# A change to a kernel

A Trainium2 kernel in raw Bass. Each change is traced through the code before it is run; then its result is given, and at the end why.

## The inputs

From the reference program:

~~~python
D_MODEL = 1024
BATCH = 1
SEQ = 256
DEPTH = 1
N_MEM = 256
EPS = 1e-5
NEG = -1e30
BIG = 1e30
N_HEADS_A = 8
N_KV_A = 2
HG_A = N_HEADS_A // N_KV_A
DH_A = 64
CMP_BLOCK = 32
CMP_STRIDE = 16
SUB_PER_CMP = CMP_BLOCK // CMP_STRIDE
SLC_BLOCK = 64
SUB_PER_SLC = SLC_BLOCK // CMP_STRIDE
N_SEL = 16
WINDOW = 512
PHI_HIDDEN = 128
Q_BLOCK = 64
N_HEADS_B = 4
DH_B = 128
CONV_K = 4
CHUNK = 64
NSA_Q = N_HEADS_A * DH_A
NSA_KV = N_KV_A * DH_A
NSA_GATES = 3 * N_HEADS_A
M_INNER = N_HEADS_B * DH_B
IN_COLS = NSA_Q + 6 * NSA_KV + NSA_GATES + 2 * M_INNER + 2 * N_HEADS_B + 2 * D_MODEL
N_HEADS_X = 4
DH_X = D_MODEL // N_HEADS_X
N_EXPERTS = 32
TOP_K = 4
D_FF = D_MODEL
SWIGLU_LIMIT = 7.0
SWIGLU_ALPHA = 1.702
MOE_BLOCK = 256
kernel_name = 'hybrid_nsa_mlstm_moe_block'
~~~

The reference program's inputs, by name, type and shape:

~~~text
x: float32 [1, 256, 1024]
mem: float32 [1, 256, 1024]
g_mix: float32 [1, 1024]
w_in: float32 [1, 1024, 4384]
pe_cmp_k: float32 [1, 32, 64]
pe_cmp_v: float32 [1, 32, 64]
w_phi1_k: float32 [1, 2048, 128]
w_phi2_k: float32 [1, 128, 64]
w_phi1_v: float32 [1, 2048, 128]
w_phi2_v: float32 [1, 128, 64]
w_conv: float32 [1, 4, 512]
b_conv: float32 [1, 512]
w_q_m: float32 [1, 4, 128, 128]
w_k_m: float32 [1, 4, 128, 128]
w_v_m: float32 [1, 4, 128, 128]
b_i: float32 [1, 4]
b_f: float32 [1, 4]
mh_gain: float32 [1, 512]
skip_m: float32 [1, 512]
w_up_a: float32 [1, 512, 1024]
w_up_b: float32 [1, 512, 1024]
w_o_mix: float32 [1, 1024, 1024]
g_x: float32 [1, 1024]
g_mem: float32 [1, 1024]
w_q_x: float32 [1, 1024, 1024]
w_k_x: float32 [1, 1024, 1024]
w_v_x: float32 [1, 1024, 1024]
w_o_x: float32 [1, 1024, 1024]
g_ffn: float32 [1, 1024]
w_router: float32 [1, 1024, 32]
b_router: float32 [1, 32]
w_gu: float32 [1, 32, 1024, 2048]
b_gu: float32 [1, 32, 2048]
w_down: float32 [1, 32, 1024, 1024]
b_down: float32 [1, 32, 1024]
g_final: float32 [1024]
~~~

## The kernel

This version passes the check below. Parts that the changes do not touch are left out, as marked.

~~~python
from contextlib import ExitStack
import concourse.bass as bass
from concourse import mybir
F32 = mybir.dt.float32
I32 = mybir.dt.int32
ALU = mybir.AluOpType
ACT = mybir.ActivationFunctionType
AX = mybir.AxisListType
P = 128
T = 256
TT = T // P
D = 1024
C = D // P
# ... lines 14 to 22 left out
NE, TOPK = 32, 4
SLOTS = 64
MORE = T // SLOTS - 1
# ... lines 26 to 36 left out
R_MIX, R_X, R_MEM, R_FFN, R_BC, R_WC, R_GAIN, R_SKIP, R_PEK, R_PEV = 0, 8, 16, 24, 32, 36, 52, 56, 64, 96
SLOT_N = 6
SLOT_W = 4096
PIECES = ["q", "kcvs", "kwg", "xm", "phi", "op", "ga0", "ga1", "gb0", "gb1",
# ... lines 41 to 46 left out
EXPERT_PIECES = ["gu0", "gu1", "gu2", "gu3", "dn0", "dn1"]
# ... lines 48 to 51 left out
HELD = (1, 6, 7, 4)
# ... lines 53 to 61 left out
def group_order():
    g = ["gmix", "tm0", "tm1", "tm2", "tm3", "rb", "q0", "q1", "vec", "kcvc", "ksvs", "kwvw", "nw", "xm0", "gn", "if", "xm1",
         "cmpA", "cmpB", "op0", "cmpT", "op1", "cmp2", "te0", "te1", "te2", "te3", "mt", "csA", "csB"]
    for h in range(HA + 1):
        if h >= 1:
            g += [f"ta{h - 1}", f"tb{h - 1}"]
        if h == 1:
            g += ["pc"]
        if h < HA:
            if h % 2 == 0:
                g += [f"sc{h + m}_{t}" for t in range(TT) for m in range(2)]
            g += product_names(2 * h)
        if h == 1:
            g += ["mv0", "mv1", "mq0", "mq1", "mq2", "mq3"]
        if 3 <= h <= 6:
            g += [f"mn{h - 3}"]
        if 2 <= h <= 5:
            g += [f"mb{h - 2}", f"ms{h - 2}"]
        if h == HA:
            g += product_names(2 * HA) + ["ty0", "ty1"]
        if h >= 2 and h % 2 == 0:
            g += [f"pv{h // 2 - 1}"]
        if h < HA:
            g += product_names(2 * h + 1)
    for n in range(4):
        g += [f"ub{n}", f"ua{n}"]
    g += [f"omP{n}" for n in SEVEN] + ["tx0", "tx1", "tx2", "tx3"]
    g += [f"qxP{n}" for n in QUERY] + ["sx0", "sx1", "sx2", "sx3", "pt0"]
    for h in range(1, HX):
        g += [f"pt{h}", f"ox{h - 1}"]
    g += [f"ox{HX - 1}"]
# ... lines 93 to 99 stand in the diff
    first, last = order.index("sc0_0"), order.index("ub0")
    held = {f"{w}P{n}" for w in WIDE for n in HELD}
    pairs, turn = [], 0
    for i, name in enumerate(order):
        if name in held:
            pairs.append((name, BANKS - 3))
            continue
        if first <= i < last and name[:2] == "sc" and int(name[2]) % 2:
            pairs.append((name, BANKS - 2 + int(name[4])))
            continue
        n = BANKS - 3 if first <= i < last else BANKS
        if name == "qxP1":
            query_bank = turn % n
# ... lines 113 to 115 left out
        elif name in ("qxP2", "qxP3", "qxP5") and turn % n == query_bank:
            turn += 1
        pairs.append((name, turn % n))
        turn += 1
    for name, b in pairs + ROUTING:
# ... lines 121 to 123 left out
AT = placed_groups()
YB = 0
GBK, UBK, XBK, ZBK = 4, 5, 6, 7
def program(nc, A, out):
    ctx = ExitStack()
    with ctx:
        def sb(name, shape, dt=F32):
            return ctx.enter_context(nc.sbuf_tensor(name, shape, dt))
        def sem(name):
            return ctx.enter_context(nc.semaphore(name))
        ps = ctx.enter_context(nc.psum_tensor("ps", [P, BANKS, 512], F32))
        ring = sb("ring", [P, SLOT_N, SLOT_W])
# ... lines 136 to 165 left out
        ident = sb("ident", [P, P])
        ones = sb("ones", [P, T])
# ... lines 168 to 200 left out
        gain2 = small(C)
        x_tok = r_x[:].rearrange("p (t d) -> p t d", t=TT)
# ... lines 203 to 207 left out
        hT = r_hT.rearrange("p (c t) -> p c t", c=C)
        memT = r_memT[:].rearrange("p (c t) -> p c t", c=C)
        oxT = memT
# ... lines 211 to 235 left out
        wr = r_gb[:, 352:352 + C * NE].rearrange("p (c e) -> p c e", c=C)
# ... lines 237 to 244 left out
        lg = r_gb[:, 0:64].rearrange("p (t e) -> p t e", t=TT)
        lgm = r_gb[:, 64:128].rearrange("p (t e) -> p t e", t=TT)
        top = r_gb[:, 128:144].rearrange("p (t e) -> p t e", t=TT)
        mask = r_gb[:, 144:208].rearrange("p (t e) -> p t e", t=TT)
        gexp = r_gb[:, 208:272].rearrange("p (t e) -> p t e", t=TT)
        gate = r_gb[:, 272:336].rearrange("p (t e) -> p t e", t=TT)
        gsum = r_gb[:, 336:340]
# ... lines 252 to 254 left out
        cnt = r_gb[0:NE, 864:865]
# ... lines 256 to 258 left out
        rank = r_gb[0:NE, 928:928 + MORE]
# ... lines 260 to 266 left out
        lge = r_gb[:, 1608:1672].rearrange("p (t e) -> p t e", t=TT)
# ... lines 268 to 270 left out
        cur = r_gb[:, 1440:1440 + SLOTS]
        bgu_rows = r_ga[:, 0:512]
# ... lines 273 to 275 left out
        x_rows = r_x[:].rearrange("p (t j q k) -> p t j k q", t=TT, j=4, k=2)
        gain_ffn = gain2.unsqueeze(2).broadcast_to([P, C, SLOTS])
        gain_half = [gain2[:, 4 * q:4 * q + 4].unsqueeze(2).broadcast_to([P, 4, 2 * SLOTS]) for q in range(2)]
        xg = r_memT[:].rearrange("p (b c s) -> p b c s", b=2, c=C)
# ... lines 280 to 285 left out
        place = r_dm[:, 0:256].rearrange("p (t s) -> p t s", t=TT)
        placeg = r_dm[:, 256:512].rearrange("p (t s) -> p t s", t=TT)
        scat = r_dm[:, 512:768]
        loaded = [sem(f"loaded{i}") for i in range(SLOT_N)]
        freed = [sem(f"freed{i}") for i in range(SLOT_N)]
        filled = [sem(f"filled{i}") for i in range(BANKS)]
        drained = [sem(f"drained{i}") for i in range(BANKS)]
# ... lines 293 to 296 left out
        small_loaded, wm_loaded, x_again, wr_loaded = sem("small_loaded"), sem("wm_loaded"), sem("x_again"), sem("wr_loaded")
        late_loaded, gfin_loaded = sem("late_loaded"), sem("gfin_loaded")
# ... lines 299 to 314 left out
        sums_ready = sem("sums_ready")
# ... lines 316 to 319 left out
        r_top, r_exp, r_gate, r_mask = sem("r_top"), sem("r_exp"), sem("r_gate"), sem("r_mask")
        r_ovf, r_sel = sem("r_ovf"), sem("r_sel")
        place_ready, placeg_ready = sem("place_ready"), sem("placeg_ready")
        gathered, xg_ready = sem("gathered"), sem("xg_ready")
        g_limited, sig_done, h_ready = sem("g_limited"), sem("sig_done"), sem("h_ready")
        cur_ready, ht_done, hT_ready, g_chain = sem("cur_ready"), sem("ht_done"), sem("hT_ready"), sem("g_chain")
        gate_done = sem("gate_done")
        first_half_freed, first_half_loaded = sem("first_half_freed"), [sem(f"first_half_loaded{j}") for j in range(HALVED)]
        pt_done, scat_ready = sem("pt_done"), sem("scat_ready")
        half_biased = sem("half_biased")
# ... lines 330 to 335 stand in the diff
        dmas = [0] * SLOT_N
        for n, name in enumerate(PIECES):
            s = n % SLOT_N
            dmas[s] += DMAS.get(name, 1)
            slot_of[name], need[name] = s, 16 * dmas[s]
        eslot = {name: (len(PIECES) + j) % SLOT_N for j, name in enumerate(EXPERT_PIECES)}
        def bank(name):
            return ps[:, AT[name][0], :]
        def drained_of(eng, name):
            b, turn = AT[name]
            eng.wait_ge(drained[b], turn + 1)
        def filled_of(eng, name):
            b, turn = AT[name]
            eng.wait_ge(filled[b], turn + 1)
        def is_block(i, n):
            return isinstance(i, int) and i == n
        def wslot(name, rows_, width):
            return ring[:, slot_of[name], 0:rows_ * width].rearrange("p (c n) -> p c n", c=rows_)
# ... lines 354 to 377 left out
        dn_dram = A["w_down"].rearrange("l e (j p k) n -> (l e) j p k n", k=4, p=P)
# ... lines 379 to 381 left out
        def _(sp):
            x_dram = A["x"][0].rearrange("(t p) d -> p t d", p=P)
            for t in range(TT):
                sp.dma_start(x_tok[:, t], x_dram[:, t]).then_inc(x_loaded[t], 16)
            def piece(name):
# ... lines 387 to 418 left out
                for dst, src in pairs:
                    sp.dma_start(dst, src).then_inc(loaded[s], 16)
            q8 = wslot("q", C, 512)
            sp.dma_start(q8[:, 0:4], w_in[:, 0:4, Q0:Q0 + 512]).then_inc(q_first, 16)
            sp.dma_start(q8[:, 4:8], w_in[:, 4:8, Q0:Q0 + 512]).then_inc(loaded[slot_of["q"]], 16)
# ... lines 424 to 447 left out
            def expert_piece(e, j):
# ... lines 449 to 454 left out
                sp.dma_start(dst, src).then_inc(loaded[s], 16)
            def first_block(part):
                for j in part:
                    filled_of(sp, LAST_USE[PIECES[len(PIECES) + j - SLOT_N]])
                    expert_piece(0, j)
            def odd_half(e, j, k):
                sp.dma_start(odd_slot[j][:, k], gu_dram[e, j][:, k]).then_inc(odd_loaded[j], 16)
            def odd_piece(e, j):
                sp.dma_start(odd_slot[j], gu_dram[e, j] if j < 4 else dn_dram[e, j - 4]).then_inc(odd_loaded[j], 16)
# ... lines 464 to 467 left out
            def even_heads(p, part=range(HEADS)):
                for j in part:
                    sp.wait_ge(freed[eslot[EXPERT_PIECES[j]]], p)
                    expert_piece(p * 2, j)
            def others(i):
                for j in range(HEADS, 6):
                    sp.wait_ge(freed[eslot[EXPERT_PIECES[j]]], i)
                    expert_piece(i, j)
            def heads(e, part):
                (odd_heads if e % 2 else even_heads)(e // 2, part)
            first_block(range(2))
# ... lines 479 to 484 left out
            odd_half(1, 2, 1)
            first_block(range(2, 4))
            filled_of(sp, "sx3")
            odd_piece(1, 4)
# ... lines 489 to 499 stand in the diff
                src, rows = (gu_dram[2, j], 2) if j < 4 else (dn_dram[2, 0], 4)
                dst = ring[:, s].rearrange("p (k n) -> p k n", k=rows)
                sp.wait_ge(first_half_freed, j + 1)
                sp.dma_start(dst[:, 0:rows // 2], src[:, 0:rows // 2]).then_inc(first_half_loaded[j], 16)
                sp.wait_ge(freed[s], 1)
                sp.dma_start(dst[:, rows // 2:rows], src[:, rows // 2:rows]).then_inc(loaded[s], 16)
            s = eslot["dn1"]
            sp.wait_ge(freed[s], 1)
            sp.dma_start(ring[:, s].rearrange("p (k n) -> p k n", k=4)[:, 2:4], dn_dram[1, 1][:, 2:4])\
                .then_inc(loaded[s], 16)
# ... lines 510 to 541 left out
            drained_of(sp, "meta")
            nblk = sp.value_load(cnt_i[0:1, 0:1], min_val=NE, max_val=NBLK)
            with sp.If(nblk > NE):
                with sp.Fori(NE, nblk) as i:
                    e = sp.value_load(cnt_i[0:1, bass.ds(i - (NE - 1), 1)], min_val=0, max_val=NE - 1)
                    for j in range(6):
                        sp.wait_ge(freed[eslot[EXPERT_PIECES[j]]], i - NE // 2 if j < HEADS else i)
                        expert_piece(e, j)
            for t in range(TT):
                for n in range(2):
                    part = slice(n * 512, (n + 1) * 512)
                    sp.wait_ge(out_ready, 2 * t + n + 1)
                    sp.dma_start(out[0, t * P:(t + 1) * P, part], x_tok[:, t, part]).then_inc(out_sem, 16)
# ... lines 555 to 558 left out
            def link(ins):
                count[0] += 1
                ins.then_inc(p_chain, 1)
                pool.wait_ge(p_chain, count[0])
# ... lines 563 to 600 left out
        def _(act):
            count = [0]
            def link(ins):
                count[0] += 1
                ins.then_inc(a_chain, 1)
                act.wait_ge(a_chain, count[0])
            def squares(n, name, src, prefix=None):
                for t in range(TT):
                    if prefix:
                        drained_of(act, f"{prefix}P{(5, 4)[t]}")
# ... lines 611 to 621 left out
            def copy(name, dst, src, func=ACT.Copy, **kw):
                filled_of(act, name)
                nc.scalar.activation(dst, src, func, **kw).then_inc(drained[AT[name][0]], 1)
# ... lines 625 to 630 left out
            nc.scalar.activation(junk["mix"][:, 0:D], x_tok[:, 0], ACT.Square, accum_out=ss[:, 0:1]).then_inc(sq_done, 1)
# ... lines 632 to 644 left out
            nc.scalar.activation(vsvw[:, 1], bank("kwvw")[:, T:2 * T].rearrange("p (t e) -> p t e", t=TT), ACT.Copy)\
                .then_inc(drained[AT["kwvw"][0]], 1)
# ... lines 647 to 667 left out
            def products_out(turn):
                for w, n in wide_products(turn):
                    gate = w in ("ga", "gb")
# ... lines 671 to 683 left out
            for h in range(HA + 1):
# ... lines 685 to 701 left out
                if h == 1:
                    for m in range(HM):
                        filled_of(act, f"mq{m}")
                        nc.scalar.activation(mqk[:, m, 0], bank(f"mq{m}")[:, 0:T], ACT.Copy)
                        nc.scalar.activation(mqk[:, m, 1], bank(f"mq{m}")[:, T:2 * T], ACT.Copy,
                                             scale=float(DM) ** -0.5).then_inc(drained[AT[f"mq{m}"][0]], 1)
# ... lines 708 to 719 left out
                if h == HA:
                    act.dma_start(x_tok, A["x"][0].rearrange("(t p) d -> p t d", p=P)).then_inc(x_again, 16)
# ... lines 722 to 724 left out
            for q in range(4):
                act.dma_start(bgu_rows[q * NE:(q + 1) * NE, :], A["b_gu"][0][:, q * 512:(q + 1) * 512])\
                    .then_inc(late_loaded, 16)
            act.dma_start(gain2.rearrange("p (j k) -> p j k", k=2), A["g_ffn"][0].rearrange("(j p k) -> p j k", p=P, k=2))\
                .then_inc(late_loaded, 16)
# ... lines 730 to 733 left out
            def cross_exp(h):
# ... lines 735 to 740 left out
                last.then_inc(drained[AT[f"sx{h}"][0]], 1)
# ... lines 742 to 757 left out
            act.dma_start(wr, A["w_router"][0].rearrange("(c p) e -> p c e", p=P)).then_inc(wr_loaded, 16)
# ... lines 759 to 761 left out
            for q in range(4):
                act.dma_start(bdn_rows[q * NE:(q + 1) * NE, :], A["b_down"][0][:, q * T:(q + 1) * T])\
                    .then_inc(late_loaded, 16)
# ... lines 765 to 770 left out
            def block_steps(i, last=False):
# ... lines 772 to 777 left out
                nc.scalar.activation(scat, ps[:, GBK, 0:T], ACT.Copy).then_inc(scat_ready, 1)
                if last:
                    square_root_table()
                act.wait_ge(freed[eslot["dn1"]], i + 1)
                nc.scalar.activation(y_slot, ps[:, ZBK, :], ACT.Copy).then_inc(yslot_ready, 1)
# ... lines 783 to 786 left out
            drained_of(act, "meta")
# ... lines 788 to 801 left out
        def _(pe):
            mm = nc.tensor.matmul
            def begin(name):
                b, turn = AT[name]
                if turn:
                    pe.wait_ge(drained[b], turn)
                return ps[:, b, :]
            def end(name, ins):
                ins.then_inc(filled[AT[name][0]], 1)
            def weights(name):
                pe.wait_ge(loaded[slot_of[name]], need[name])
# ... lines 813 to 835 left out
            def chunks_of(prefix):
                return lambda k: drained_of(pe, f"{prefix}{k // 2}")
# ... lines 838 to 890 left out
            def narrow(name, cols_, src, ready=None):
                o = begin(name)
                for k in range(C):
                    if ready:
                        ready(k)
                    j = 32 * (k % 4)
                    last = mm(o[j:j + 32, 0:T], cols_(k), src[:, k, :], start=(k < 4), stop=(k >= 4),
                              skip_group_check=True)
                end(name, last)
# ... lines 900 to 967 left out
            def wide_product(w, n):
# ... lines 969 to 984 left out
                for c in range(1 if w == "vx" else 4):
                    for k in range(4):
                        first, final = c == 0 and k == 0 and n not in HELD[1:], k == 3
# ... lines 988 to 1107 left out
            drained_of(pe, "ty1")
            for n in range(4):
                w = wslot("ub", HM, D)
                end(f"ub{n}", feature_group(f"ub{n}", [stationary(w, 2 * n), stationary(w, 2 * n + 1)], ybT, HM))
                if n == 0:
# ... lines 1113 to 1119 stand in the diff
                    for k in part:
                        last = mm(o, lhs(k), rhs[:, k], start=(k == 0), stop=(k == 3), skip_group_check=True)
                    if part[-1] == 3:
                        end(f"{prefix}P{n}", last)
                def upper_left(k):
                    ready(k)
                    return src[:, k, 0:P]
                def upper_right(k):
                    ready(4 + k)
                    return src[:, 4 + k, 0:P]
                weights(f"{piece_name}1")
                product(1, upper_left, w1[:, 0:4])
                product(2, upper_right, w1[:, 4:8])
                weights(f"{piece_name}0")
                pe.wait_ge(sums_ready, 5 * turn + 1)
                product(3, lambda k: sums[:, 3, k], w2[:, 4:8])
                pe.wait_ge(sums_ready, 5 * turn + 3)
                product(6, lambda k: sums[:, 1, k], w1[:, 0:4])
                product(7, lambda k: sums[:, 2, k], w2[:, 0:4])
                pe.wait_ge(sums_ready, 5 * turn + 4)
                product(5, lambda k: sums[:, 0, k], w2[:, 4:8])
                pe.wait_ge(sums_ready, 5 * turn + 5)
                product(4, lambda k: src[:, 4 + k, P:2 * P], w1[:, 4:8], range(2))
                drained_of(pe, f"{prefix}P5")
                transpose4(f"{turned}0", x_tok, 0)
                transpose4(f"{turned}1", x_tok, 1)
                product(4, lambda k: src[:, 4 + k, P:2 * P], w1[:, 4:8], range(2, 4))
                oo = [begin(f"{turned}2"), begin(f"{turned}3")]
                for t in range(TT):
                    drained_of(pe, f"{prefix}P{(2, 4)[t]}")
                    for n in range(2):
                        for j in range(2):
                            last = nc.tensor.transpose(oo[n][:, j * T + t * P:j * T + t * P + P],
# ... lines 1153 to 1158 stand in the diff
                b11, b12, b21, b22 = query_blocks()
                tokens, weight = {1: (a11, b11), 2: (a12, b21), 3: (sums[:, 3], b22), 6: (sums[:, 1], b11),
                                  5: (sums[:, 0], b22), 7: (sums[:, 2], b12), 4: (a22, b21)}[n]
                if n < 3:
# ... lines 1163 to 1170 left out
                o = begin(f"qxP{n}") if part[0] == 0 else bank(f"qxP{n}")
                for c in part:
                    for k in range(4):
                        last = mm(o[:, c * P:(c + 1) * P], weight[:, k, c * P:(c + 1) * P], tokens[:, k],
                                  start=(c == 0 and k == 0 and n in (1, 2, 3, 5)), stop=(k == 3), skip_group_check=True)
                if part[-1] == 3:
# ... lines 1177 to 1194 left out
            def cross_values(h):
                drained_of(pe, f"pt{h}")
                o = begin(f"ox{h}")
# ... lines 1198 to 1201 left out
                end(f"ox{h}", last)
# ... lines 1203 to 1211 left out
            for h in range(HX):
                cross_scores(h)
            cross_turn(0)
            for h in range(1, HX):
# ... lines 1216 to 1253 stand in the diff
                    for t in range(TT):
                        last = mm(ps[:, XBK, c * SLOTS:(c + 1) * SLOTS], x_rows[:, t, c // 2, c % 2],
                                  place[:, t, 0:SLOTS], start=(t == 0), stop=(t == 1))
                last.then_inc(gathered, 1)
            def scatter():
                for t in range(TT):
                    for n in range(2):
                        half = slice(n * SLOTS, (n + 1) * SLOTS)
                        last = mm(ps[:, YB + 2 * t + n, :], scat[half, t * P:(t + 1) * P], y_slot[half, :],
                                  start=False, stop=False, skip_group_check=True)
                    last.then_inc(scattered[t], 1)
            def halves(bk, stationary_, moving, start, stop):
                for n in range(2):
                    last = mm(ps[n * SLOTS:(n + 1) * SLOTS, bk, :], stationary_, moving(n), start=start, stop=stop,
                              skip_group_check=True)
                return last
            def slots_by_expert():
                o = begin("pos")
                mm(o[0:NE, 0:T], mask[:, 0], strict, start=True, stop=False)
                mm(o[0:NE, P:T], mask[:, 1], strict[:, 0:P], start=False, stop=True)
# ... lines 1274 to 1290 left out
            def further_tables():
# ... lines 1292 to 1296 left out
                for t in range(TT):
                    mm(o[:, t * 16:(t + 1) * 16], posT[:, t * P:(t + 1) * P], blksel[:, more], start=True, stop=False)
                    mm(o[:, t * 16:(t + 1) * 16], ones[0:NE, 0:P], blkoff[:, more], start=False, stop=True)
                    last = mm(o[:, (2 + t) * 16:(3 + t) * 16], gateT4[0:NE, t * P:(t + 1) * P], blksel[:, more],
                              start=True, stop=True)
                end("blk", last)
            def down_biases():
                drained_of(pe, "cnt")
                for half in range(2):
                    if half:
                        pe.wait_ge(half_biased, 4)
                    for t in range(TT):
                        for n in range(2):
                            strip = slice((2 * n + half) * NE, (2 * n + half + 1) * NE)
                            mm(ps[:, YB + 2 * t + n, half * T:(half + 1) * T], gateT4[strip, t * P:(t + 1) * P],
                               bdn_rows[strip, :], start=False, stop=False, skip_group_check=True).then_inc(half_biased, 1)
            def second_half(j, i):
                if is_block(i, NE - 1) and j >= 3:
                    pe.wait_ge(rest_loaded[j - 3], 16)
            def piece_rows(j, uses, odd):
                if odd and j < HEADS:
                    pe.wait_ge(odd_loaded[j], uses * 16 + (32 if j < 3 else 16))
                    return lambda k, a: odd_slot[j][:, k, a:a + 512]
# ... lines 1320 to 1339 stand in the diff
                    for k in range(2):
                        if k == 1:
                            second_half(j, i)
                        kk = 2 * j + k
                        for b in range(2):
                            last = halves(GBK + b, xs_(kk), lambda n: w(k, b * D + n * 512), False, kk == 7)
                            if b == 0 and kk == 7:
                                last.then_inc(gate_done, 1)
                        if is_block(i, 0) and k == 0 and j < HALVED:
                            last.then_inc(first_half_freed, 1)
                    last.then_inc(odd_freed[j] if odd and j < HEADS else freed[eslot[EXPERT_PIECES[j]]], 1)
                    after(j)
            def turn_places():
                for t in range(TT):
                    last = nc.tensor.transpose(ps[:, GBK, t * P:(t + 1) * P], placeg[:, t], ident[:])
                last.then_inc(pt_done, 1)
            def turn_hidden():
                for c in range(4):
                    last = nc.tensor.transpose(ps[:, ZBK, c * P:(c + 1) * P], hact_rows[:, c], ident[:])
                last.then_inc(ht_done, 1)
            def down(i, heads_used, odd):
                for j in range(2):
# ... lines 1362 to 1371 left out
                    last.then_inc(odd_freed[4 + j] if odd and 4 + j < HEADS else freed[eslot[EXPERT_PIECES[4 + j]]], 1)
            def tables(j):
# ... lines 1374 to 1380 left out
                else:
                    down_biases()
                    drained_of(pe, "blk")
                    drained_of(pe, "meta")
            def second_half_gather(j):
                if j == 0:
                    gather_half(ZBK, 1)
            def expert_block(i, pair, buf, odd, with_tables=False):
                if not is_block(i, 0):
                    pe.wait_ge(xg_ready, pair * 2 + 2)
                if with_tables:
# ... lines 1392 to 1397 stand in the diff
                    scatter()
                pe.wait_ge(placeg_ready, i + 1)
                pe.wait_ge(g_limited, i + 1)
                turn_places()
                if not (is_block(i, NE - 2) or is_block(i, NE - 1)):
                    pe.wait_ge(place_ready, pair + 2)
                    pe.wait_ge(xg_ready, i + 2)
                    gather_half(XBK, odd)
                pe.wait_ge(h_ready, i + 1)
                turn_hidden()
                if not is_block(i, NE - 1):
                    pe.wait_ge(cur_ready, i + 2)
                    pe.wait_ge(scat_ready, i + 1)
                    biases()
                pe.wait_ge(hT_ready, i + 1)
                down(i, pair, odd)
            def late_block(i):
                pe.wait_ge(place_ready, i - (NE // 2 - 1))
                gather_late()
                pe.wait_ge(cur_ready, i + 1)
                biases()
                pe.wait_ge(xg_ready, i + 1)
                gate_up(lambda kk: xg[:, 0, kk, 0:SLOTS], i, i - NE // 2, False, lambda j: None)
# ... lines 1421 to 1426 left out
                down(i, i - NE // 2, False)
                pe.wait_ge(yslot_ready, i + 1)
                pe.wait_ge(scat_ready, i + 1)
                scatter()
# ... lines 1431 to 1447 stand in the diff
            four_blocks(6, 0)
            four_blocks(7)
            pe.wait_ge(yslot_ready, NE)
            pe.wait_ge(scat_ready, NE)
# ... lines 1452 to 1457 left out
        def _(dve):
            count = [0]
            V = nc.vector
            def link(ins):
                count[0] += 1
                ins.then_inc(v_chain, 1)
                dve.wait_ge(v_chain, count[0])
            def drain(name, ins):
                ins.then_inc(drained[AT[name][0]], 1)
            def norm(n, src, dst):
                dve.wait_ge(sq_done, 2 * n + 1)
                V.tensor_scalar(msq[:, 2 * n:2 * n + 2], ss[:, 2 * n:2 * n + 2], 1.0 / D, EPS, ALU.mult, ALU.add)\
                    .then_inc(msq_ready, 1)
                dve.wait_ge(std_ready, n + 1)
                link(V.reciprocal(rstd[:, 2 * n:2 * n + 2], std[:, 2 * n:2 * n + 2]))
                for t in range(TT if dst is not None else 0):
                    V.tensor_scalar(dst[:, t], src[:, t], rstd[:, 2 * n + t:2 * n + t + 1], None, ALU.mult)\
                        .then_inc(xs_ready, 1)
# ... lines 1476 to 1482 left out
            V.memset(ones[:], 1.0).then_inc(ones_ready, 1)
# ... lines 1484 to 1511 left out
            def difference_of_right(w):
                b11, b12, b21, b22 = wide_blocks(w)
                for piece_ in (f"{w}0", f"{w}1"):
                    dve.wait_ge(loaded[slot_of[piece_]], need[piece_])
# ... lines 1516 to 1783 left out
            for n in range(4):
# ... lines 1785 to 1789 left out
                if n == 2:
                    for piece_ in ("qx0", "qx1"):
                        dve.wait_ge(loaded[slot_of[piece_]], need[piece_])
# ... lines 1793 to 1797 left out
            def residual_and_turned(prefix, piece_name, src, scale, turned, g0, turn):
                w1, w2 = wslot(f"{piece_name}1", C, 512), wslot(f"{piece_name}0", C, 512)
                b11, b21, b12, b22 = w1[:, 0:4], w1[:, 4:8], w2[:, 0:4], w2[:, 4:8]
                a11, a12, a21, a22 = (src[:, k:k + 4, t:t + P] for t in (0, P) for k in (0, 4))
                def product_added(n):
                    name = f"{prefix}P{n}"
                    filled_of(dve, name)
                    for t, half in ADDED_TO[n]:
                        xv = x_tok[:, t, half * 512:(half + 1) * 512]
                        last = V.scalar_tensor_tensor(out=xv, in0=bank(name), scalar=scale, in1=xv, op0=ALU.mult, op1=ALU.add)
                    drain(name, last)
                    drained_of(dve, name)
                link(V.tensor_tensor(sums[:, 0], a21, a22, ALU.add))
                V.tensor_tensor(sums[:, 2], a11, a21, ALU.subtract)
                link(V.tensor_tensor(sums[:, 1], sums[:, 0], a11, ALU.subtract))
                V.tensor_tensor(sums[:, 3], a12, sums[:, 1], ALU.subtract).then_inc(sums_ready, 1)
                for slot in (f"{piece_name}0", f"{piece_name}1"):
                    dve.wait_ge(loaded[slot_of[slot]], need[slot])
                V.tensor_tensor(b12, b22, b12, ALU.subtract).then_inc(sums_ready, 1)
                dve.wait_ge(sums_ready, 5 * turn + 2)
                filled_of(dve, f"{prefix}P1")
                V.tensor_tensor(b11, b12, b11, ALU.add).then_inc(sums_ready, 1)
                dve.wait_ge(sums_ready, 5 * turn + 3)
                product_added(1)
                product_added(2)
                filled_of(dve, f"{prefix}P3")
                V.tensor_tensor(b22, b22, b11, ALU.subtract).then_inc(sums_ready, 1)
                product_added(3)
                product_added(6)
                V.tensor_tensor(b21, b21, b11, ALU.subtract).then_inc(sums_ready, 1)
                product_added(7)
                product_added(5)
                gained(f"{turned}0", hT, g0, 0)
                gained(f"{turned}1", hT, g0, 1)
                product_added(4)
                gained(f"{turned}2", hT, g0, 2)
                gained(f"{turned}3", hT, g0, 3)
# ... lines 1835 to 1867 left out
            def cross_max(h):
# ... lines 1869 to 1871 left out
                link(V.tensor_reduce(nmaxx[:, j], bank(name).rearrange("p (t m) -> p t m", t=TT), AX.X, ALU.max,
# ... lines 1873 to 1887 left out
            cross_max(3)
            cross_turned(1)
            cross_inv(3)
            for h in range(2, HX):
# ... lines 1892 to 1903 stand in the diff
            for t in range(TT):
                last = V.scalar_tensor_tensor(out=lg[:, t], in0=bank("rt")[:, t * NE:(t + 1) * NE],
                                              scalar=rstd[:, 6 + t:7 + t], in1=brow, op0=ALU.mult, op1=ALU.add)
            drain("rt", last)
            drained_of(dve, "rt")
            for t in range(TT):
# ... lines 1910 to 1927 stand in the diff
            link(V.scalar_tensor_tensor(out=own, in0=bank("slot")[:, 0:2 * NE].rearrange("p (t e) -> p t e", t=TT),
                                        scalar=1024.0, in1=mask, op0=ALU.add, op1=ALU.mult))
            drain("slot", V.tensor_scalar(own, own, -1024.0, None, ALU.add))
            drained_of(dve, "slot")
            def find_slots(i, experts):
                for e in range(experts):
                    for t in range(TT):
                        last = V.tensor_scalar(place[:, t, e * SLOTS:(e + 1) * SLOTS], iota_s[:, 0:SLOTS],
                                               pos_b[:, t, bass.ds(i + e, 1)], rstd[:, 6 + t:7 + t],
                                               ALU.is_equal, ALU.mult)
                last.then_inc(place_ready, 1)
            def take_half(n, bank_, buf, q):
# ... lines 1940 to 1945 stand in the diff
                                ALU.mult).then_inc(xg_ready, 1)
            def further_blocks():
                filled_of(dve, "pos")
                link(V.tensor_copy(posT, bank("pos")[0:NE, T:2 * T]))
                link(V.scalar_tensor_tensor(out=posT, in0=bank("pos")[0:NE, 0:T], scalar=1024.0, in1=posT, op0=ALU.add,
                                            op1=ALU.mult))
                drain("pos", V.tensor_scalar(posT, posT, -1024.0, None, ALU.add))
                filled_of(dve, "cnt")
                V.tensor_copy(gateT4, bank("cnt")[:, 0:T])
                drain("cnt", V.tensor_copy(cnt, bank("cnt")[0:NE, T:T + 1]))
                drained_of(dve, "cnt")
                for c in range(MORE):
                    last = V.tensor_scalar(ovf[:, c:c + 1], cnt, float(SLOTS * (c + 1)), None, ALU.is_gt)
# ... lines 1959 to 1962 left out
                filled_of(dve, "rank")
                drain("rank", V.tensor_copy(rank, bank("rank")[0:NE, 0:MORE]))
                drained_of(dve, "rank")
# ... lines 1966 to 1978 left out
                link(V.tensor_copy(metas[:, 1:17], bank("meta")[0:1, 0:16]))
                link(V.tensor_reduce(metas[:, 0:1], bank("meta")[0:1, 16:16 + MORE], AX.X, ALU.add))
                link(V.tensor_scalar(metas[:, 0:1], metas[:, 0:1], float(NE), None, ALU.add))
                drain("meta", V.tensor_copy(cnt_i[:, 0:17], metas[:, 0:17]))
                filled_of(dve, "blk")
                V.tensor_copy(pos_b[:, :, more], bank("blk")[:, 0:32].rearrange("p (t b) -> p t b", t=TT))
                drain("blk", V.tensor_copy(gate_b[:, :, more], bank("blk")[:, 32:64].rearrange("p (t b) -> p t b", t=TT)))
# ... lines 1986 to 1990 left out
            def hidden(i, pair, odd):
                dve.wait_ge(gate_done, i + 1)
                V.tensor_scalar(gact, ps[:, GBK, :], 7.0, None, ALU.min).then_inc(g_limited, 1)
                dve.wait_ge(odd_freed[3] if odd else freed[eslot["gu3"]], pair + 1)
                V.tensor_scalar(uact, ps[:, UBK, :], -7.0, 7.0, ALU.max, ALU.min).then_inc(g_chain, 1)
# ... lines 1996 to 2001 left out
                V.tensor_tensor(hact, uact, sig_last if is_block(i, NE - 1) else sig, ALU.mult).then_inc(h_ready, 1)
            def hidden_turned(i):
                dve.wait_ge(ht_done, i + 1)
                V.tensor_copy(hactT.rearrange("p c n s -> p (c n s)"), ps[:, ZBK, :]).then_inc(hT_ready, 1)
            def block_steps(i, pair, buf, odd, with_tables=False):
# ... lines 2007 to 2016 left out
                if not (is_block(i, NE - 2) or is_block(i, NE - 1)):
                    take_half(i + 2, XBK, 1 - buf, odd)
# ... lines 2019 to 2032 left out
            link(V.tensor_tensor(gexp, gexp, mask, ALU.mult))
            link(V.tensor_reduce(gsum[:, 0:2], gexp, AX.X, ALU.add))
            link(V.reciprocal(gsum[:, 2:4], gsum[:, 0:2]))
            V.tensor_tensor(gate, gexp, gsum[:, 2:4].unsqueeze(2).broadcast_to([P, TT, NE]), ALU.mult)\
                .then_inc(r_gate, 1)
# ... lines 2038 to 2044 stand in the diff
                four_blocks(n)
            four_blocks(6, 0)
            four_blocks(7)
            V.memset(eps_col, EPS).then_inc(eps_ready, 1)
# ... lines 2049 to 2054 left out
            for t in range(TT):
# ... lines 2056 to 2058 left out
                for n in range(2):
                    part = slice(n * 512, (n + 1) * 512)
                    V.scalar_tensor_tensor(out=x_tok[:, t, part], in0=ps[:, YB + 2 * t + n, :], scalar=rstd[:, t:t + 1],
                                           in1=gfin[:, part], op0=ALU.mult, op1=ALU.mult).then_inc(out_ready, 1)
# ... lines 2063 to 2081 left out
~~~

## The check

Each version is built for the chip and then run in the instruction-level simulator with its race detector on. The run must end, and the outputs must be finite and agree with the reference within bounds. A version can fail by a data race, a semaphore race, a deadlock, NaN or inf, wrong values, a read of memory that it has not written, or a refusal by the build. The simulator fills memory that was never written with NaN and refuses most reads of bytes that still belong to an earlier tile.

## Change 1, to the kernel above

~~~diff
--- before.py
+++ after.py
@@ -93,7 +93,7 @@
     g += [f"roP{n}" for n in SEVEN] + ["tf0", "tf1", "tf2", "tf3"]
     return g
 BANKS = 8
-ROUTING = [("rw", 7), ("rt", 5), ("slot", 4), ("pos", 7), ("cnt", 6), ("rank", 7), ("meta", 6), ("blk", 7)]
+ROUTING = [("rw", 3), ("rt", 2), ("slot", 6), ("pos", 7), ("cnt", 6), ("rank", 7), ("meta", 6), ("blk", 7)]
 def placed_groups():
     at, uses = {}, [0] * BANKS
     order = group_order()
@@ -330,6 +330,8 @@
         yslot_ready, scattered = sem("yslot_ready"), [sem(f"scattered{t}") for t in range(TT)]
         rest_loaded = [sem(f"rest_loaded{j}") for j in range(3)]
         second_down_loaded = sem("second_down_loaded")
+        first_down_loaded = [sem(f"first_down_loaded{j}") for j in range(2)]
+        first_gathered, xg_first = sem("first_gathered"), sem("xg_first")
         eps_ready, fin_std, fin_rstd = sem("eps_ready"), sem("fin_std"), sem("fin_rstd")
         out_ready, out_sem = sem("out_ready"), sem("out_sem")
         slot_of, need = {}, {}
@@ -489,11 +491,17 @@
             sp.dma_start(second_down, dn_dram[1, 1][:, 0:2]).then_inc(second_down_loaded, 16)
             filled_of(sp, "ox3")
             odd_half(1, 0, 1)
-            first_block(range(4, 5))
+            down_slot = [ring[:, eslot[name]].rearrange("p (k n) -> p k n", k=4) for name in ("dn0", "dn1")]
+            filled_of(sp, "roP7")
+            sp.dma_start(down_slot[0][:, 0:2], dn_dram[0, 0][:, 0:2]).then_inc(first_down_loaded[0], 16)
+            sp.wait_ge(sums_ready, 10)
+            sp.dma_start(down_slot[1][:, 0:2], dn_dram[0, 1][:, 0:2]).then_inc(first_down_loaded[1], 16)
             filled_of(sp, "roP5")
+            sp.dma_start(down_slot[0][:, 2:4], dn_dram[0, 0][:, 2:4]).then_inc(loaded[eslot["dn0"]], 16)
             odd_half(1, 1, 0)
-            first_block(range(5, 6))
-            filled_of(sp, "rt")
+            filled_of(sp, "roP4")
+            sp.dma_start(down_slot[1][:, 2:4], dn_dram[0, 1][:, 2:4]).then_inc(loaded[eslot["dn1"]], 16)
+            filled_of(sp, "rw")
             odd_half(1, 1, 1)
             for j in range(HALVED):
                 s = eslot[EXPERT_PIECES[j]]
@@ -1113,7 +1121,7 @@
                     drained_of(pe, "pv3")
                 w = wslot("ua", PAIRS, D)
                 end(f"ua{n}", feature_group(f"ua{n}", [stationary(w, 2 * n), stationary(w, 2 * n + 1)], yaT, PAIRS))
-            def project_and_turn(prefix, piece_name, src, turned, ready, turn):
+            def project_and_turn(prefix, piece_name, src, turned, ready, turn, between=None):
                 w1, w2 = wslot(f"{piece_name}1", C, 512), wslot(f"{piece_name}0", C, 512)
                 def product(n, lhs, rhs, part=range(4)):
                     o = begin(f"{prefix}P{n}") if part[0] == 0 else bank(f"{prefix}P{n}")
@@ -1153,6 +1161,8 @@
                                                        x_tok[:, t, (4 + 2 * n + j) * P:(5 + 2 * n + j) * P], ident[:])
                         if t == TT - 1:
                             end(f"{turned}{2 + n}", last)
+                    if t == 0 and between:
+                        between()
             project_and_turn("om", "om", sga, "tx", lambda k: pe.wait_ge(merged_ready, k // 2 + 1), 0)
             def cross_query(n, part=range(4)):
                 a11, a12, a21, a22 = token_blocks(hT)
@@ -1216,38 +1226,56 @@
                 cross_turn(h)
                 cross_values(h - 1)
             cross_values(HX - 1)
-            project_and_turn("ro", "ox", oxT, "tf", chunks_of("ox"), 1)
+            def router_rows(part):
+                for k in part:
+                    drained_of(pe, f"tf{k // 2}")
+                    j = 32 * (k % 4)
+                    last = mm(bank("rw")[j:j + 32, 0:T], wr[:, k, :], hT[:, k, :], start=(k < 4), stop=(k >= 4),
+                              skip_group_check=True)
+                return last
+            def router_first_rows():
+                begin("rw")
+                pe.wait_ge(wr_loaded, 16)
+                router_rows(range(4))
+            project_and_turn("ro", "ox", oxT, "tf", chunks_of("ox"), 1, router_first_rows)
             def residual_start(t, n):
                 b = YB + 2 * t + n
                 drained_of(pe, [name for name in AT if AT[name][0] == b][-1])
                 mm(ps[:, b, :], ident[:], x_tok[:, t, n * 512:(n + 1) * 512], start=True, stop=False,
                    skip_group_check=True)
-            residual_start(0, 0)
             residual_start(0, 1)
-            pe.wait_ge(wr_loaded, 16)
-            narrow("rw", lambda k: wr[:, k, :], hT, chunks_of("tf"))
-            residual_start(1, 0)
+            end("rw", router_rows(range(4, 8)))
             drained_of(pe, "rw")
             o = begin("rt")
             for t in range(TT):
                 last = mm(o[:, t * NE:(t + 1) * NE], rw4[:, t * P:(t + 1) * P], stack4, start=True, stop=True)
             end("rt", last)
-            b = YB + 3
-            drained_of(pe, [name for name in AT if AT[name][0] == b][-1])
-            for n in range(2):
-                mm(ps[:, b, :], ident[:], x_tok[:, 1, n * 512:(n + 1) * 512], start=True, stop=True)
+            def biases(part=range(2)):
+                for b in part:
+                    for n in range(2):
+                        q = 2 * b + n
+                        mm(ps[n * SLOTS:(n + 1) * SLOTS, GBK + b, :], cur[q * NE:(q + 1) * NE, :],
+                           bgu_rows[q * NE:(q + 1) * NE, :], start=True, stop=False, skip_group_check=True)
+            for name in group_order()[-BANKS:]:
+                if AT[name][0] >= GBK:
+                    drained_of(pe, name)
+            pe.wait_ge(late_loaded, 16 * 9)
+            pe.wait_ge(cur_ready, 1)
+            biases(range(1))
             pe.wait_ge(r_mask, 1)
             pe.wait_ge(consts, 3)
             o = begin("slot")
             mm(o[:, 0:NE], strict[:, 0:P], mask[:, 0], start=True, stop=True)
             mm(o[:, NE:2 * NE], strict[:, P:T], mask[:, 0], start=True, stop=False)
             end("slot", mm(o[:, NE:2 * NE], strict[:, 0:P], mask[:, 1], start=False, stop=True))
-            residual_start(1, 1)
-            def gather_half(buf, q):
+            biases(range(1, 2))
+            def gather_half(buf, q, first=False):
                 for c in range(4):
                     for t in range(TT):
-                        last = mm(ps[:, buf, c * P:(c + 1) * P], x_rows[:, t, 2 * q + c // 2, c % 2],
-                                  place[:, t], start=(t == 0), stop=(t == 1))
+                        last = mm(ps[:, ZBK if first and c < 2 else buf, c * P:(c + 1) * P],
+                                  x_rows[:, t, 2 * q + c // 2, c % 2], place[:, t], start=(t == 0), stop=(t == 1))
+                    if first and c == 1:
+                        last.then_inc(first_gathered, 1)
                 last.then_inc(gathered, 1)
             def gather_late():
                 for c in range(C):
@@ -1320,20 +1348,19 @@
                 s = eslot[EXPERT_PIECES[j]]
                 pe.wait_ge(loaded[s], uses * 16 + (16 * dmas[s] + 16))
                 w = ring[:, s].rearrange("p (k n) -> p k n", k=2 if j < 4 else 4)
+                if j >= 4 and is_block(uses, 0):
+                    pe.wait_ge(first_down_loaded[j - 4], 16)
                 if j == 5 and is_block(uses, 1):
                     pe.wait_ge(second_down_loaded, 16)
                     return lambda k, a: (second_down if k < 2 else w)[:, k, a:a + 512]
                 return lambda k, a: w[:, k, a:a + 512]
-            def biases(part=range(2)):
-                for b in part:
-                    for n in range(2):
-                        q = 2 * b + n
-                        mm(ps[n * SLOTS:(n + 1) * SLOTS, GBK + b, :], cur[q * NE:(q + 1) * NE, :],
-                           bgu_rows[q * NE:(q + 1) * NE, :], start=True, stop=False, skip_group_check=True)
             def gate_up(xs_, i, heads_used, odd, after):
                 for j in range(4):
-                    if is_block(i, 0) and j % 2 == 0:
-                        pe.wait_ge(xg_ready, 1 + j // 2)
+                    if is_block(i, 0):
+                        if j == 0:
+                            pe.wait_ge(xg_first, 1)
+                        else:
+                            pe.wait_ge(xg_ready, 1 + j // 2)
                     if is_block(i, 2) and j < HALVED:
                         pe.wait_ge(first_half_loaded[j], 16)
                     w = piece_rows(j, heads_used if j < HEADS else i, odd)
@@ -1392,6 +1419,10 @@
                     pe.wait_ge(yslot_ready, i)
                 gate_up(lambda kk: xg[:, buf, kk, odd * SLOTS:(odd + 1) * SLOTS], i, pair, odd,
                         tables if with_tables else second_half_gather if is_block(i, 0) else lambda j: None)
+                if is_block(i, 1):
+                    residual_start(0, 0)
+                    residual_start(1, 0)
+                    residual_start(1, 1)
                 if not is_block(i, 0):
                     pe.wait_ge(yslot_ready, i)
                     pe.wait_ge(scat_ready, i)
@@ -1431,17 +1462,9 @@
             def four_blocks(n, tables_in=None):
                 for e in range(4):
                     expert_block(n * 4 + e, n * 2 + e // 2, e // 2, e % 2, e == tables_in)
-            for name in group_order()[-BANKS:]:
-                if AT[name][0] in (XBK, ZBK):
-                    drained_of(pe, name)
-            drained_of(pe, "rt")
             drained_of(pe, "slot")
-            pe.wait_ge(late_loaded, 16 * 9)
-            pe.wait_ge(cur_ready, 1)
-            biases(range(1))
             pe.wait_ge(place_ready, 1)
-            gather_half(XBK, 0)
-            biases(range(1, 2))
+            gather_half(XBK, 0, True)
             four_blocks(0)
             with pe.Fori(1, 6) as n:
                 four_blocks(n)
@@ -1892,12 +1915,12 @@
                 filled_of(dve, f"ox{h - 2}")
                 cross_turned(h)
             drained_of(dve, "ox3")
-            residual_and_turned("ro", "ox", oxT, 1.0, "tf", R_FFN, 1)
-            norm(3, None, None)
             def pick_expert(i):
                 V.tensor_copy(cur, blksel4[:, bass.ds(i, 1)].broadcast_to([P, SLOTS])).then_inc(cur_ready, 1)
             dve.wait_ge(consts, 3)
             pick_expert(0)
+            residual_and_turned("ro", "ox", oxT, 1.0, "tf", R_FFN, 1)
+            norm(3, None, None)
             filled_of(dve, "rw")
             drain("rw", V.tensor_copy(rw4, bank("rw")[:, 0:T]))
             filled_of(dve, "rt")
@@ -1910,18 +1933,15 @@
                 last = V.max(top[:, t], lg[:, t])
             link(last)
             fourth = top[:, :, 3:4].broadcast_to([P, TT, NE])
+            link(V.tensor_tensor(gate, lg, fourth, ALU.is_gt))
             V.tensor_tensor(lge, lg, fourth, ALU.is_equal)
-            link(V.tensor_tensor(gate, lg, fourth, ALU.is_gt))
+            link(V.tensor_reduce(gsum[:, 0:2], gate, AX.X, ALU.add))
+            for t in range(TT):
+                last = V.tensor_tensor_scan(lgm[:, t], ones[:, 0:NE], lge[:, t], gsum[:, t:t + 1], ALU.mult, ALU.add)
+            link(last)
+            link(V.scalar_tensor_tensor(out=lge, in0=lgm, scalar=float(TOPK), in1=lge, op0=ALU.is_le, op1=ALU.mult))
+            V.tensor_tensor(mask, gate, lge, ALU.add).then_inc(r_mask, 1)
             V.tensor_scalar(negtop.unsqueeze(2), top[:, :, 0:1], -1.0, None, ALU.mult).then_inc(r_top, 1)
-            for t in range(TT):
-                V.tensor_tensor_scan(lgm[:, t], ones[:, 0:NE], lge[:, t], 0.0, ALU.mult, ALU.add)
-            link(V.tensor_reduce(gsum[:, 0:2], gate, AX.X, ALU.add))
-            link(V.tensor_scalar(gsum[:, 0:2], gsum[:, 0:2], -1.0, float(TOPK), ALU.mult, ALU.add))
-            for t in range(TT):
-                last = V.scalar_tensor_tensor(out=lge[:, t], in0=lgm[:, t], scalar=gsum[:, t:t + 1], in1=lge[:, t],
-                                              op0=ALU.is_le, op1=ALU.mult)
-            link(last)
-            V.tensor_tensor(mask, gate, lge, ALU.add).then_inc(r_mask, 1)
             dve.wait_ge(r_mask, 1)
             filled_of(dve, "slot")
             own = pos_b[:, :, 0:NE]
@@ -1940,6 +1960,13 @@
                 dve.wait_ge(gathered, n + 1)
                 V.tensor_tensor(xg[:, buf, 4 * q:4 * q + 4], ps[:, bank_, :].rearrange("p (c s) -> p c s", c=4),
                                 gain_half[q], ALU.mult).then_inc(xg_ready, 1)
+            def take_first():
+                dve.wait_ge(first_gathered, 1)
+                V.tensor_tensor(xg[:, 0, 0:2], ps[:, ZBK, 0:T].rearrange("p (c s) -> p c s", c=2),
+                                gain2[:, 0:2].unsqueeze(2).broadcast_to([P, 2, 2 * SLOTS]), ALU.mult).then_inc(xg_first, 1)
+                dve.wait_ge(gathered, 1)
+                V.tensor_tensor(xg[:, 0, 2:4], ps[:, XBK, T:2 * T].rearrange("p (c s) -> p c s", c=2),
+                                gain2[:, 2:4].unsqueeze(2).broadcast_to([P, 2, 2 * SLOTS]), ALU.mult).then_inc(xg_ready, 1)
             def take_late(i):
                 dve.wait_ge(gathered, i + 1)
                 V.tensor_tensor(xg[:, 0, :, 0:SLOTS], ps[:, XBK, :].rearrange("p (c s) -> p c s", c=C), gain_ffn,
@@ -2038,7 +2065,7 @@
             dve.wait_ge(r_gate, 1)
             link(V.tensor_copy(gate_b[:, :, 0:NE], gate))
             dve.wait_ge(late_loaded, 16 * 9)
-            take_half(0, XBK, 0, 0)
+            take_first()
             take_half(1, ZBK, 0, 1)
             four_blocks(0)
             with dve.Fori(1, 6) as n:
~~~

### Trace

**Step 1. The hunks in order.**
- `ROUTING`: `rw` 7→3, `rt` 5→2, `slot` 4→6. `pos`, `cnt`, `rank`, `meta`, `blk` stay.
- New semaphores `first_down_loaded[0..1]`, `first_gathered`, `xg_first`.
- SP: the first block's `dn0` and `dn1` load in halves behind `roP7`, `sums_ready` 10, `roP5`, `roP4`. `odd_half(1, 1, 1)` waits for `rw` instead of `rt`.
- PE: `between` hook; `rw` split into rows 0–3 and 4–7; only `residual_start(0, 1)` stays early; biases move up; dummy matmuls go; `gather_half` gains `first`.
- `piece_rows`: extra wait. `gate_up`: block 0 waits change. Block 1 gets three `residual_start` calls.
- DVE: `pick_expert(0)` earlier, top-k tie handling rewritten, `take_first` added.

**Step 2. Can `begin("rw")` in the hook block forever?** It waits for bank 3's previous group. If that were `tf2` or `tf3`, whose `end` comes only at t=1, PE would block itself. The bank has to be reconstructed. Turns before `sc0_0`: 30. In the middle region, names outside the products and odd `sc`: 49. Unheld products: 3 per wide weight, as `HELD` takes 4 of 7. Then ub/ua 8, om 7, tx 4, qx, sx/pt/ox 12, ro 7. Lines 113–115 are left out; `start=(... n in (1, 2, 3, 5))` suggests that qxP6, 7 and 4 share P1's bank, so qx takes 4 turns. Then `tf0` sits at turn 121+3W: bank 2 for W=3, bank 5 for W=4. With W=4, tf0..3 are 5, 6, 7, 0 and roP6, P7, P5, P4 are 1, 2, 3, 4, so `rw` follows roP5. With W=3, `rw` follows tf1, which the hook needs anyway. Neither blocks, though this rests on a reconstruction.

**Step 3. The hook's data.** Rows 0–3 wait for `tf0`, `tf1`. DVE runs `gained` on both before `product_added(4)`, so PE's later wait for roP4 is served: P4's `filled` was issued before the hook. The four start=True matmuls take partitions 0, 32, 64, 96, a quadrant each, so no start clears another's bits. Rows 4–7 add after `tf2`, `tf3`; between them come only transposes in other banks and `residual_start(0, 1)` in bank 1. `wr_loaded` 16 is waited for first; the ACT issue stands before its routing work, with some lines left out.

**Step 4. Are the down halves overwriting live weights?** `w2` (ox0) holds b12 in rows 0:4 and b22 in 4:8; `w1` (ox1) holds b11 and b21. Last PE uses: b12 in P7, b22 in P5, b11 in P6, b21 in P4. If dn0 is in ox0's slot and dn1 in ox1's (the end of `PIECES` is left out, but the waits fit only this), then dn0[0:2] after `roP7` covers b12; DVE's last read of b12 made b11 and incremented `sums_ready` to 8, which PE waited for before P6. For dn1[0:2], DVE's last read of b11 is `V.tensor_tensor(b21, b21, b11, ...)`, the tenth increment; the SP already passed P7, behind P6. The Trainium skill's TensorE page has matmuls complete in program order. The second halves wait for P5 and P4. Each half is 2048 floats and matches the row split.

**Step 5. Load counts.** `loaded` of dn0 and dn1 still gets one 16 for block 0. `if j >= 4 and is_block(uses, 0)` adds the other half. `HEADS` is 5 by `odd_piece(1, 4)`, so odd j=4 returns earlier; j=5 sees uses=i. Only block 0 meets the new wait. That agrees.

**Step 6. `odd_half(1, 1, 1)` behind `rw`.** The half is 2048 floats, the size of `hT`; half 0 behind roP5 is the size of `sums`. If it covers `hT`, `filled` of `rw` comes after all eight row matmuls, the last readers. If `rw4` also lay there, the DMA would race with its copy and the `rt` matmuls. The line placing `odd_slot` and `rw4` is left out, so this stays an unclosed doubt.

**Step 7. Residuals in block 1.** Bank 0 waits for its last group, banks 2 and 3 for `rt` and `rw`, since `AT` appends `ROUTING` last. They run before the first `scatter()`, which block 0 skips. `down_biases` belongs to `tables`, in block 24. `residual_start(0, 1)` follows PE's wait for roP4, the last addition to `x_tok`. Start=True thus precedes every accumulation in all four banks.

**Step 8. Biases.** The loop drains the last eight groups with banks ≥ 4, then `late_loaded` 144 (4+1+4 DMAs) and `cur_ready` 1. `rt` and `slot` no longer use banks 4 and 5, so nothing clears the bias. Does waiting for `late_loaded` before `slot` make a cycle? The ACT DMAs stand before its block steps; three lines before the last four are left out, and no printed line ties them to `slot`. `pick_expert(0)` is issued after `consts` 3, ahead of all of this on DVE.

**Step 9. First gather.** `slot` in bank 6 is drained before `gather_half(XBK, 0, True)`. c=0,1 go to bank 7 columns 0:256, c=2,3 to bank 6 columns 256:512. `first_gathered` comes at c==1, and DVE then reads bank 7 while PE writes bank 6. Columns and shapes match `take_first`: [P,2,128], one PSUM input each. Would `gather_half(ZBK, 1)` overwrite bank 7 too soon? It follows j=0, and j=0 waited for `xg_first` 1. Bank 6 is rewritten after `xg_ready` 2.

**Step 10. Block 0 waits.** j=0 uses kk 0,1 (`xg_first`); j=1 uses kk 2,3 (`xg_ready` 1); j=2,3 use 4–7 (`xg_ready` 2). `take_first` increments `xg_ready` once, as the removed `take_half` did, so later counts hold; `gathered` likewise.

**Step 11. Top-k.** The old rule kept a tie when scan ≤ 4−count; the new seeds the scan with count and keeps it when ≤ 4. Same values. `gate` is linked before the reduce; `gsum` is linked before the scans read it as a [P,1] scalar; the second scan is linked before `lge` is rewritten. `lge` is written ahead of the linked reduce on DVE's FIFO queue, whose completion count is waited for. The Trainium skill's VectorE page warns that the drain alone does not make a read safe, and here a linked instruction stands between. `negtop` after `mask` only delays `r_top`; PE's `slot` needs `r_mask`, not `r_top`.

**Step 12. Weighing.** No printed line gives a failure. The remaining doubts are unseen placements: bank 3's predecessor (deadlock), `odd_slot[1]` against `rw4` (data race). The riskiest new access is the DMA over b11, closed by `sp.wait_ge(sums_ready, 10)`. The version is expected to pass.

Verdict before the run: it passes the check (chance of passing: 77 in 100).

### Result

The version passed the check. It also gave the right result on a Trainium2 chip.

## Why change 1 passed

A near version failed with a data race:

~~~text
PsumBankConflict: PSUM bank conflict (core 0): DVE READ(ps) and the earlier PE WRITE(ps) both use PSUM bank 6, partitions 0-31, and nothing orders them: the earlier instruction is PE instruction #1175 and engine DVE is only synchronized with PE instructions through #1171.
Prior Instruction I-2524 :  PE Matmult out=[dt.float32@ps_set+3456:[[4096, 128], [1, 128]]] in=[dt.float32@r_dm_set+128:[[1024, 128], [1, 128]], dt.float32@r_x_set+1281:[[2048, 128], [2, 128]]] start_tensor_calc=False stop_tensor_calc=True tile_size=(128, 128) tile_position=(0, 0)  update:S[gathered]++1
[cut]
~~~

From that version to this one:

~~~diff
--- before.py
+++ after.py
@@ -1273,6 +1273,6 @@
                 for c in range(4):
                     for t in range(TT):
-                        last = mm(ps[:, buf, c * P:(c + 1) * P], x_rows[:, t, 2 * q + c // 2, c % 2],
-                                  place[:, t], start=(t == 0), stop=(t == 1))
+                        last = mm(ps[:, ZBK if first and c < 2 else buf, c * P:(c + 1) * P],
+                                  x_rows[:, t, 2 * q + c // 2, c % 2], place[:, t], start=(t == 0), stop=(t == 1))
                     if first and c == 1:
                         last.then_inc(first_gathered, 1)
@@ -1963,5 +1963,5 @@
             def take_first():
                 dve.wait_ge(first_gathered, 1)
-                V.tensor_tensor(xg[:, 0, 0:2], ps[:, XBK, 0:T].rearrange("p (c s) -> p c s", c=2),
+                V.tensor_tensor(xg[:, 0, 0:2], ps[:, ZBK, 0:T].rearrange("p (c s) -> p c s", c=2),
                                 gain2[:, 0:2].unsqueeze(2).broadcast_to([P, 2, 2 * SLOTS]), ALU.mult).then_inc(xg_first, 1)
                 dve.wait_ge(gathered, 1)
~~~

The likeliest break was the first gather and the read beside it. `first_gathered` fires at c == 1, t == 1, so DVE reads columns 0:256 while PE still issues the four matmuls of c = 2 and c = 3.

In this version `ZBK if first and c < 2 else buf` sends c = 0, 1 to bank 7 and c = 2, 3 to bank 6. `take_first` reads `ps[:, ZBK, 0:T]`, and reads bank 6 only after `gathered`.

The near version put both in bank 6. The message fits this exactly: DVE is synchronized through #1171, and the reported write is #1175, four matmuls later. Its address `ps_set+3456` is 6 × 512 + 384, the columns of c = 3; it has start False and updates `gathered`. So it is c = 3, t = 1.

The columns were disjoint, yet the message objects to the bank and partitions 0-31. The rule is the Trainium skill's PSUM page: two engines must not access one bank × quadrant at once, whatever the columns.

Reuse is guarded too: `gather_half(ZBK, 1)` follows j = 0, which waited for `xg_first`, and bank 6 is next gathered into after `xg_ready` 2.

The trace in hindsight. The forecast was right. Step 9 decided it: "DVE then reads bank 7 while PE writes bank 6", with both reuse waits checked. Step 12 ranked the DMA over b11 as riskier than this bank split, but the near version's conflict was here.

The recounts hold: 30 and 49 turns, tf0 at 121+3W, `sums_ready` 8 and 10, `late_loaded` 144.

Step 2 rested on a guessed W and the left-out bank lines, step 4 on the unseen end of `PIECES`, step 5 on an inferred `HEADS`, steps 3 and 8 on unseen ACT lines. The passing run settles the deadlock doubt about bank 3. For `odd_slot[1]` against `rw4`, the race detector reported nothing; the placement itself stays unprinted.

To carry over. When a semaphore is moved earlier so that VectorE can read part of a PSUM result while TensorE writes the rest, check that the two parts lie in different banks (or quadrants); disjoint columns of one bank are not enough.
